# A change to a kernel

A Trainium2 kernel in Tile. Each change is traced through the code before it is run; then its result is given, and at the end why.

## The inputs

From the reference program:

~~~python
D_MODEL = 1024
BATCH = 1
SEQ = 512
DEPTH = 2
N_EVEN = (DEPTH + 1) // 2
N_ODD = DEPTH // 2
D_A = D_MODEL // 2
D_B = D_MODEL // 2
CONV_A = 31
CONV_B = 3
D_IN_EVEN = 2 * D_A + 3 * D_B
D_RNN = D_MODEL
RNN_BLOCK = 256
RNN_HEADS = D_RNN // RNN_BLOCK
CONV_C = 4
LRU_C = 8.0
N_EXPERTS = 16
N_EXPERT_GROUPS = 4
EXPERTS_PER_GROUP = N_EXPERTS // N_EXPERT_GROUPS
TOP_K = 2
D_EXPERT = D_MODEL
MOE_BLOCK = 128
LN_EPS = 1e-5
ALPHA = (2.0 * DEPTH) ** 0.25
BETA = (8.0 * DEPTH) ** -0.25
kernel_name = "hybrid_conformer_shortconv_rglru_grouped_moe_deepnorm"
_drawn_inputs = setup_inputs
def setup_inputs(seed: int = 0) -> dict:
    key = jax.random.key(seed)
    ks = jax.random.split(key, 26)
    nrm = lambda k, shape, s: jax.random.normal(k, shape, jnp.float32) * s
    a0 = jax.random.uniform(ks[19], (N_ODD, D_RNN), jnp.float32, 0.9, 0.999)
    s0 = a0 ** (1.0 / LRU_C)
    lam = jnp.log(s0) - jnp.log1p(-s0)
    return {
        "x": nrm(ks[0], (BATCH, SEQ, D_MODEL), 1.0),
        "ln1_g": 1.0 + nrm(ks[1], (DEPTH, D_MODEL), 0.02),
        "ln1_b": nrm(ks[2], (DEPTH, D_MODEL), 0.02),
        "ln2_g": 1.0 + nrm(ks[3], (DEPTH, D_MODEL), 0.02),
        "ln2_b": nrm(ks[4], (DEPTH, D_MODEL), 0.02),
        "even_w_in": nrm(ks[5], (N_EVEN, D_MODEL, D_IN_EVEN), D_MODEL ** -0.5),
        "even_a_dw": nrm(ks[6], (N_EVEN, CONV_A, D_A), CONV_A ** -0.5),
        "even_a_dw_b": nrm(ks[7], (N_EVEN, D_A), 0.02),
        "even_a_ln_g": 1.0 + nrm(ks[8], (N_EVEN, D_A), 0.02),
        "even_a_ln_b": nrm(ks[9], (N_EVEN, D_A), 0.02),
        "even_b_dw": nrm(ks[10], (N_EVEN, CONV_B, D_B), CONV_B ** -0.5),
        "even_w_out": nrm(ks[11], (N_EVEN, D_A + D_B, D_MODEL), BETA * (D_A + D_B) ** -0.5),
        "odd_w_in": nrm(ks[12], (N_ODD, D_MODEL, 2 * D_RNN), D_MODEL ** -0.5),
        "odd_c_dw": nrm(ks[13], (N_ODD, CONV_C, D_RNN), CONV_C ** -0.5),
        "odd_c_dw_b": nrm(ks[14], (N_ODD, D_RNN), 0.02),
        "odd_w_gate_a": nrm(ks[15], (N_ODD, RNN_HEADS, RNN_BLOCK, RNN_BLOCK), RNN_BLOCK ** -0.5),
        "odd_b_gate_a": nrm(ks[16], (N_ODD, RNN_HEADS, RNN_BLOCK), 0.02),
        "odd_w_gate_x": nrm(ks[17], (N_ODD, RNN_HEADS, RNN_BLOCK, RNN_BLOCK), RNN_BLOCK ** -0.5),
        "odd_b_gate_x": nrm(ks[18], (N_ODD, RNN_HEADS, RNN_BLOCK), 0.02),
        "odd_lam": lam,
        "odd_w_out": nrm(ks[20], (N_ODD, D_RNN, D_MODEL), BETA * D_RNN ** -0.5),
        "w_router": nrm(ks[21], (D_MODEL, N_EXPERTS), D_MODEL ** -0.5),
        "b_router": nrm(ks[22], (N_EXPERTS,), 0.01),
        "moe_w1": nrm(ks[23], (DEPTH, N_EXPERTS, D_MODEL, D_EXPERT), D_MODEL ** -0.5),
        "moe_w3": nrm(ks[24], (DEPTH, N_EXPERTS, D_MODEL, D_EXPERT), D_MODEL ** -0.5),
        "moe_w2": nrm(ks[25], (DEPTH, N_EXPERTS, D_EXPERT, D_MODEL), BETA * D_EXPERT ** -0.5),
    }
def setup_inputs(seed=0):
    import zlib
    import numpy as np
    out = dict(_drawn_inputs(seed))
    spreads = {}
    factors = {'even_a_ln_g': 3.03, 'even_a_ln_b': 4.335, 'odd_b_gate_a': 32.962, 'odd_b_gate_x': 8.0}
    for name, (base, spread) in spreads.items():
        noise = np.random.default_rng([zlib.crc32(name.encode()), seed]).standard_normal(out[name].shape)
        drawn = base * np.exp(spread * noise) if base else spread * noise
        out[name] = __import__('jax').numpy.asarray(drawn.astype(out[name].dtype))
    for name, factor in factors.items():
        out[name] = (out[name] * factor).astype(out[name].dtype)
    return out
~~~

## The kernel

This version passes the check below. Parts that the changes do not touch are left out, as marked.

~~~python
import math
from collections import deque
from contextlib import ExitStack
import concourse.bass as bass
import concourse.tile as tile
from concourse import mybir
from concourse.bass import ds
from concourse.masks import make_identity
from concourse._compat import with_exitstack
F32 = mybir.dt.float32
F32R = mybir.dt.float32r
BF = mybir.dt.bfloat16
I32 = mybir.dt.int32
AF = mybir.ActivationFunctionType
OP = mybir.AluOpType
AX = mybir.AxisListType
P = 128
T = 512
NT = T // P
D = 1024
KD = D // P
HALF = 512
E = 16
NG = 4
EPG = E // NG
EPS = 1e-5
ALPHA = 4.0 ** 0.25
LRU_C = 8.0
NV = 39
NW = 18
def pt(ap, p=P):
    return ap.rearrange("(k p) n -> p k n", p=p)
class Stream:
    def __init__(self, k, cap):
        self.k, self.cap = k, cap
        self.queue, self.live, self.ready = deque(), deque(), deque()
        self.lead = 0
        self.lo = k.nc.vector
    def plan(self, n, src):
        self.queue.append((n, src))
    def plan_cols(self, w, c):
        self.plan(KD, pt(w)[:, :, c * P:(c + 1) * P])
    def plan_rows(self, w, k):
        self.plan(1, pt(w)[:, k:k + 1])
    def plan_expert(self, w1, w3, w2):
        for h in range(2):
            for k in range(0, KD, 2):
                for w in (w1, w3):
                    self.plan(2, pt(w)[:, k:k + 2, h * HALF:(h + 1) * HALF])
        for k in range(KD):
            self.plan_rows(w2, k)
    def pump(self, cap=None):
        while self.queue and len(self.live) < (self.cap if cap is None else cap):
            n, src = self.queue.popleft()
            raw = self.k.V([P, n, D // n], F32, "raw")
            self.k.nc.sync.dma_start(raw, src)
            self.live.append((n, raw))
    def split(self):
        if not self.live:
            self.pump(1)
        n, raw = self.live.popleft()
        wh = self.k.V([P, n, D // n], F32R, "wh")
        wl = self.k.V([P, n, D // n], F32R, "wl")
        self.k.nc.scalar.activation(wh, raw, AF.Copy)
        self.lo.tensor_tensor(wl, raw, wh.bitcast(F32), op=OP.subtract)
        self.pump()
        return wh, wl
    def get(self):
        w = self.ready.popleft() if self.ready else self.split()
        self.ahead()
        return w
    def ahead(self):
        while len(self.ready) < self.lead and (self.live or self.queue):
            self.ready.append(self.split())
class Trunk:
    def __init__(self, ctx, tc, I, out, dbg=None):
        self.tc, self.nc, self.I, self.out = tc, tc.nc, I, out
        self.dbg = dbg or {}
        self.cp = ctx.enter_context(tc.tile_pool(name="consts", bufs=1))
        self.vp = ctx.enter_context(tc.tile_pool(name="vp", bufs=NV))
        self.wp = ctx.enter_context(tc.tile_pool(name="wp", bufs=NW))
        self.sp = ctx.enter_context(tc.tile_pool(name="small", bufs=3))
        self.pp = ctx.enter_context(tc.tile_pool(name="psum", bufs=8, space=bass.MemoryType.PSUM))
        self.n = 0
        self.kept = None
        self.ws = Stream(self, 4)
    def nm(self, s):
        self.n += 1
        return f"{s}{self.n}"
    def take(self, pool, shape, dt, s, tag):
        if self.kept is None:
            return pool.tile(list(shape), dt, name=self.nm(s), tag=tag)
        key = (tag, s, tuple(shape))
        if key not in self.kept:
            self.kept[key] = pool.tile(list(shape), dt, name=self.nm(s), tag=tag)
        return self.kept[key]
    def V(self, shape, dt=F32, s="v"):
        return self.take(self.vp, shape, dt, s, "v")
    def W(self, shape, dt=F32, s="w"):
        return self.take(self.wp, shape, dt, s, "w")
    def bank(self, shape=(P, HALF), s="b"):
        return self.take(self.pp, shape, F32, s, "b")
    def C(self, shape, dt=F32, s="c"):
        n = self.nm(s)
        return self.cp.tile(shape, dt, name=n, tag=n)
    def S(self, shape, dt=F32, s="s", bufs=3):
        return self.sp.tile(shape, dt, name=self.nm(s), tag=s, bufs=bufs)
    def hilo(self, hi, lo, src):
        self.nc.scalar.activation(hi, src, AF.Copy)
        self.nc.vector.tensor_tensor(lo, src, hi.bitcast(F32), op=OP.subtract)
    def consts(self):
        nc = self.nc
# ... lines 113 to 118 left out
        self.tri = self.C([P, P], BF)
        nc.gpsimd.affine_select(out=self.tri, in_=self.ones, pattern=[[1, P]], compare_op=OP.is_gt,
                                fill=0.0, base=0, channel_multiplier=-1)
        it = self.C([P, P], F32)
        nc.gpsimd.iota(it, pattern=[[1, P]], base=0, channel_multiplier=0,
                       allow_small_or_imprecise_dtypes=True)
        self.iota = self.C([P, P], BF)
        nc.vector.tensor_copy(self.iota, it)
        ip = self.C([P, 1], F32)
        nc.gpsimd.iota(ip, pattern=[[0, 1]], base=0, channel_multiplier=1,
                       allow_small_or_imprecise_dtypes=True)
        self.dum = self.C([P, 2], F32)
# ... lines 131 to 135 left out
        for t in range(NT):
            nc.gpsimd.memset(self.aux[:, t, :, 0:1], float(t))
        nc.vector.tensor_copy(self.aux[:, :, :, 1:2].rearrange("p t e o -> p (t e o)"),
                              ip[:, 0:1].broadcast_to([P, NT * E]))
        nc.gpsimd.memset(self.aux[:, :, :, 2:3], 1.0)
        self.mhalf = self.C([P, 8], F32)
        nc.vector.memset(self.mhalf, -0.5)
        self.wr = self.C([P, KD, E], F32)
        nc.gpsimd.dma_start(self.wr, pt(self.I["w_router"]))
        self.br = self.C([P, E], F32)
        br = self.I["b_router"]
        nc.gpsimd.dma_start(self.br, bass.AP(tensor=br.tensor, offset=br.offset, ap=[[0, P], [1, E]]))
    def param_rows(self, rows, width, q):
        src = self.V([P, 1024], F32, "prow")
        self.nc.vector.memset(src[:, 0:width], 0.0)
        o = 0
        for r in rows:
            q.dma_start(src[o:o + r.shape[0], 0:width], r)
            o += r.shape[0]
        return src, width, o
    def channel_params(self, src, width, n):
        nc = self.nc
        res = self.C([P, width // P, n])
        for c0 in range(0, width // P, 4):
            ps = self.bank([P, 4, P], "pp")
            for c in range(4):
                nc.tensor.transpose(ps[:, c], src[:, (c0 + c) * P:(c0 + c + 1) * P], self.ident)
            nc.vector.tensor_copy(res[:, c0:c0 + 4, :], ps[:, :, 0:n])
        return res
    def bcast_rows(self, vec, s):
        t = self.V([P, D], F32, s)
        self.nc.scalar.dma_start(t, bass.AP(tensor=vec.tensor, offset=vec.offset, ap=[[0, P], [1, D]]))
        return t
    def stats(self, parts):
        nc = self.nc
        st = self.S([P, 2, 6], F32, "bst")
        for h, q in enumerate(parts):
            nc.vector.bn_stats(st[:, h], q)
        mv = self.S([P, 5], F32, "mv", bufs=4)
        nc.vector.bn_aggr(mv[:, 0:2], st[:, 0:len(parts)])
        nc.vector.tensor_scalar(mv[:, 2:3], mv[:, 1:2], EPS, None, op0=OP.add)
        nc.gpsimd.tensor_tensor(mv[:, 3:4], mv[:, 2:3], self.mhalf[:, 0:1], op=OP.pow)
        return mv
    def halves(self, z):
        return [z[:, h * HALF:(h + 1) * HALF] for h in range(2)]
    def layer_norm(self, o, z, g, b):
        nc = self.nc
        mv = self.stats(self.halves(z))
        nc.vector.scalar_tensor_tensor(o, z, mv[:, 0:1], g, op0=OP.subtract, op1=OP.mult)
        nc.vector.scalar_tensor_tensor(o, o, mv[:, 3:4], b, op0=OP.mult, op1=OP.add)
    def turn_half(self, xs):
        res = []
        for b in range(KD // 2):
            ps = self.bank([P, 2, 2 * P], "xp")
            for j in range(2):
                for t, x in enumerate(xs):
                    self.nc.tensor.transpose(ps[:, j, t * P:(t + 1) * P],
                                             x[:, (2 * b + j) * P:(2 * b + j + 1) * P], self.ident)
            res.append(ps)
        return res
    def scaled(self, ps, b, gb, on_act):
        nc = self.nc
        v = self.W([P, 2, 2 * P], F32, "xv")
        for j in range(2):
            g = gb[:, 2 * b + j]
            if on_act:
                nc.scalar.activation(v[:, j], ps[:, j], AF.Identity, bias=g[:, 1:2], scale=g[:, 0:1])
            else:
                nc.vector.tensor_scalar(v[:, j], ps[:, j], g[:, 0:1], g[:, 1:2], op0=OP.mult, op1=OP.add)
        return v
    def split_half(self, xT, src, b, half):
        c = slice(half * 2 * P, (half + 1) * 2 * P)
        if b not in xT:
            xT[b] = [self.V([P, 2, T], F32R, "xT") for _ in range(2)]
        hi, lo = xT[b]
        self.hilo(hi[:, :, c], lo[:, :, c], src)
    def pairs_in(self, xT):
        return [(xT[k // 2][0][:, k % 2], xT[k // 2][1][:, k % 2]) for k in range(KD)]
    def mm3(self, ps, pairs):
        nc = self.nc
        n = len(pairs)
        for i, ((ah, al), (bh, bl)) in enumerate(pairs):
            nc.tensor.matmul(ps, ah, bh, start=(i == 0), stop=False)
            nc.tensor.matmul(ps, ah, bl, start=False, stop=False)
        for i, ((ah, al), (bh, bl)) in enumerate(pairs):
            nc.tensor.matmul(ps, al, bh, start=False, stop=(i == n - 1))
    def project_in(self, xT, w):
        wh, wl = w
        ps = self.bank()
        self.mm3(ps, [((wh[:, k], wl[:, k]), xT[k]) for k in range(KD)])
        return ps
    def out_begin(self, korder):
        self.wo, self.wo_left, self.po = {}, list(korder), {}
    def out_weights(self, n):
        for _ in range(min(n, len(self.wo_left))):
            self.wo[self.wo_left.pop(0)] = self.ws.get()
    def out_part(self, t, ks, mix, first, last):
        nc = self.nc
        if first:
            self.po[t] = [self.bank(), self.bank()]
        for i, k in enumerate(ks):
            while k not in self.wo:
                self.out_weights(1)
            mh, ml = mix(k, t)
            wh, wl = self.wo[k]
            for a, w in ((mh, wh), (ml, wh), (mh, wl)):
                for h in range(2):
                    nc.tensor.matmul(self.po[t][h], a, w[:, 0, h * HALF:(h + 1) * HALF],
                                     start=(first and i == 0 and a is mh and w is wh),
                                     stop=(last and i == len(ks) - 1 and w is wl))
    def out_finish(self, t, x, g, b):
        nc = self.nc
        z = self.V([P, D], F32, "z")
        for h, ps in enumerate(self.po.pop(t)):
            sl = slice(h * HALF, (h + 1) * HALF)
            nc.vector.scalar_tensor_tensor(z[:, sl], x[:, sl], ALPHA, ps, op0=OP.mult, op1=OP.add)
        self.layer_norm(z, z, g, b)
        return z
    def plan_even(self):
        self.order0 = []
        for i in range(4):
            self.order0 += [i, 4 + i]
        for i in range(4):
            self.order0 += [12 + i, 16 + i, 8 + i]
        ks = self.korder(0)
        for idx, c in enumerate(self.order0):
            self.ws.plan_cols(self.I["even_w_in"][0], c)
            if idx >= 16:
                for _ in range(2):
                    self.ws.plan_rows(self.I["even_w_out"][0], ks.pop(0))
    def korder(self, layer):
        return list(range(KD)) if layer else [4, 5, 6, 7, 0, 1, 2, 3]
    def conv_mixer(self, xT, prm):
        nc, ws = self.nc, self.ws
        W_A, B_A, W_B = 0, 31, 34
        self.out_begin(self.korder(0))
        self.mixb, self.conv = {}, {}
        todo, active = deque(), []
        def conv_v(i, av):
            acc = self.bank(s="cv")
            nc.vector.tensor_scalar(acc, av, prm[:, i, W_A + 30:W_A + 31], prm[:, i, B_A:B_A + 1],
                                    op0=OP.mult, op1=OP.add)
            yield
            for s in range(1, 31):
                nc.vector.scalar_tensor_tensor(acc[:, s:], av[:, 0:T - s], prm[:, i, 30 - s:31 - s],
                                               acc[:, s:], op0=OP.mult, op1=OP.add)
                yield
            sb = self.W([P, T], F32, "cacc")
            nc.scalar.activation(sb, acc, AF.Copy)
            self.conv[i] = sb
        def conv_g(i, av):
            acc = self.W([P, T], F32, "cacc")
            nc.scalar.activation(acc, av, AF.Identity, bias=prm[:, i, B_A:B_A + 1],
                                 scale=prm[:, i, W_A + 30:W_A + 31])
            self.conv[i] = acc
            for s in range(1, 31):
                tmp = self.W([P, T], F32, "ctmp")
                nc.scalar.activation(tmp[:, 0:T - s], av[:, 0:T - s], AF.Copy, scale=prm[:, i, 30 - s:31 - s])
                nc.gpsimd.tensor_tensor(acc[:, s:], acc[:, s:], tmp[:, 0:T - s], op=OP.add)
                yield
        def taps(n):
            while n > 0 and (active or todo):
                while todo and len(active) < 2:
                    active.append(todo.popleft())
                g = active.pop(0)
                try:
                    next(g)
                    active.append(g)
                    n -= 1
                except StopIteration:
                    pass
        side = None
        pend = {}
        for idx, c in enumerate(self.order0):
            ws.lo = nc.vector if idx < 3 else nc.gpsimd
            if idx == 14:
                ws.cap = 6
            ps = self.project_in(xT, ws.get())
            if idx >= 16:
                self.out_weights(2)
            if c < 4:
                pend["val"] = ps
            elif c < 8:
                i = c - 4
                av = self.W([P, T], F32, "av")
                nc.scalar.activation(av, ps, AF.Sigmoid)
                nc.vector.tensor_tensor(av, av, pend.pop("val"), op=OP.mult)
                if i == 0:
                    side = conv_g(i, av)
                else:
                    todo.append(conv_v(i, av))
            elif c >= 16:
                i = c - 16
                cx = pend.pop("c")
                nc.vector.tensor_tensor(cx, cx, ps, op=OP.mult)
                y = self.W([P, T], F32, "by")
                nc.vector.tensor_scalar(y, cx, prm[:, i, W_B + 2:W_B + 3], None, op0=OP.mult)
                for s in (1, 2):
                    nc.vector.scalar_tensor_tensor(y[:, s:], cx[:, 0:T - s], prm[:, i, W_B + 2 - s:W_B + 3 - s],
                                                   y[:, s:], op0=OP.mult, op1=OP.add)
                pend["y"] = y
            elif c >= 12:
                pend["c"] = self.W([P, T], F32, "cc")
                nc.scalar.activation(pend["c"], ps, AF.Copy)
            else:
                i = c - 8
                y = pend.pop("y")
                nc.vector.tensor_tensor(y, y, ps, op=OP.mult)
                m = self.V([P, 2, T], F32R, "mixb")
                self.hilo(m[:, 0], m[:, 1], y)
                self.mixb[4 + i] = m
            taps(6)
            for _ in range(2):
                if side is not None and next(side, 0) == 0:
                    side = None
        while side is not None:
            if next(side, 0) == 0:
                side = None
        taps(10 ** 6)
    def even_out(self, prm, x_src, g, b):
        nc = self.nc
        G_A, BE_A = 32, 33
        nt, am = {}, {}
        def norm(t):
            ps = self.bank()
            for i in range(4):
                nc.tensor.transpose(ps[:, i * P:(i + 1) * P], self.conv[i][:, t * P:(t + 1) * P], self.ident)
            mv = self.stats([ps])
            nt[t] = self.W([P, HALF], F32, "nt")
            nc.vector.tensor_scalar(nt[t], ps, mv[:, 0:1], mv[:, 3:4], op0=OP.subtract, op1=OP.mult)
        def back(t):
            ps = self.bank([P, 4, P])
            for i in range(4):
                nc.tensor.transpose(ps[:, i], nt[t][:, i * P:(i + 1) * P], self.ident)
            sl = self.W([P, 4, P], F32, "sl")
            for i in range(4):
                nc.scalar.activation(sl[:, i], ps[:, i], AF.Silu,
                                     bias=prm[:, i, BE_A:BE_A + 1], scale=prm[:, i, G_A:G_A + 1])
            am[t] = self.V([P, 2, 4, P], F32R, "mixa")
            self.hilo(am[t][:, 0], am[t][:, 1], sl)
        def mix(k, t):
            if k < 4:
                return am[t][:, 0, k], am[t][:, 1, k]
            return tuple(self.mixb[k][:, j, t * P:(t + 1) * P] for j in range(2))
        A, B = [0, 1, 2, 3], [4, 5, 6, 7]
        x1 = {}
        def finish(t):
            x1[t] = self.out_finish(t, x_src(t), g, b)
        self.out_part(0, B, mix, True, False)
        self.out_part(1, B, mix, True, False)
# ... lines 386 to 393 left out
        back(2)
        finish(0)
        back(3)
        self.out_part(1, A, mix, False, True)
        finish(1)
        self.out_part(2, A, mix, False, True)
        self.router_tile(0, x1.pop(0))
        finish(2)
        self.out_part(3, B, mix, True, False)
        self.router_tile(1, x1.pop(1))
        self.out_part(3, A, mix, False, True)
        self.router_tile(2, x1.pop(2))
        finish(3)
        self.router_tile(3, x1.pop(3), True)
    def plan_odd(self):
        I, ws = self.I, self.ws
        w_in = I["odd_w_in"][0]
        for c in (8, 9):
            ws.plan_cols(w_in, c)
        for hp in range(2):
            for w in (I["odd_w_gate_a"], I["odd_w_gate_x"]):
                ws.plan(4, w[0][2 * hp:2 * hp + 2].rearrange("h (k p) n -> p (h k) n", p=P))
            for c in ((10, 11, 12) if hp == 0 else (13, 14, 15)):
                ws.plan_cols(w_in, c)
        for c in range(8):
            ws.plan_cols(w_in, c)
        for k in self.korder(1):
            ws.plan_rows(I["odd_w_out"][0], k)
    def lru_scale(self, lam):
        nc, n = self.nc, KD
        t = self.C([P, 8, n])
        nc.vector.tensor_scalar(t[:, 0], lam, -1.0, None, op0=OP.mult)
        nc.vector.tensor_tensor(t[:, 1], t[:, 0], lam, op=OP.min)
        nc.vector.memset(t[:, 2], math.e)
        nc.gpsimd.tensor_tensor(t[:, 3], t[:, 2], t[:, 1], op=OP.pow)
        nc.vector.tensor_scalar(t[:, 4], t[:, 3], 2.0, None, op0=OP.add)
        nc.vector.reciprocal(t[:, 4], t[:, 4])
        nc.vector.tensor_tensor(t[:, 4], t[:, 3], t[:, 4], op=OP.mult)
        nc.vector.tensor_tensor(t[:, 5], t[:, 4], t[:, 4], op=OP.mult)
        nc.vector.memset(t[:, 6], 1.0 / 19.0)
        for c in range(17, 0, -2):
            nc.vector.tensor_tensor(t[:, 6], t[:, 6], t[:, 5], op=OP.mult)
            nc.vector.tensor_scalar(t[:, 6], t[:, 6], 1.0 / c, None, op0=OP.add)
        nc.vector.tensor_tensor(t[:, 6], t[:, 6], t[:, 4], op=OP.mult)
        nc.vector.tensor_scalar(t[:, 7], t[:, 0], 0.0, LRU_C / 2, op0=OP.max, op1=OP.mult)
        nc.vector.scalar_tensor_tensor(t[:, 7], t[:, 6], LRU_C, t[:, 7], op0=OP.mult, op1=OP.add)
        return t[:, 7]
    def rglru_mixer(self, xT, prm, lsc):
        nc, ws, v = self.nc, self.ws, self.nc.vector
        W_C, B_C, B_GA, B_GX = 0, 4, 5, 6
        hs, self.mixo = {}, {}
        xc, xch = {}, {}
        wg = {}
        work = deque()
        def recurrence(h, tp, sq, t1):
            hv = self.V([P, 2, T], F32, "hv")
            for i in range(2):
                aa = self.W([P, T], F32, "aa")
                v.tensor_scalar(tp[i], tp[i], 1.0, None, op0=OP.add)
                v.reciprocal(tp[i], tp[i])
                yield 3.7
                v.tensor_scalar(aa, tp[i], 2.0, -1.0, op0=OP.mult, op1=OP.add)
                v.tensor_tensor(tp[i], tp[i], sq[i], op=OP.mult)
                v.tensor_tensor(t1[i], t1[i], tp[i], op=OP.mult)
                yield 1.6
                v.tensor_tensor_scan(hv[:, i], aa, t1[i], 0.0, op0=OP.mult, op1=OP.add)
                hs[2 * h + i] = hv[:, i]
                yield 1.1
        def spend(budget, until=None):
            while work and (until not in hs if until is not None else budget > 0):
                c = next(work[0], None)
                if c is None:
                    work.popleft()
                else:
                    budget -= c
        def gates(h):
            tp, sq, t1 = [], [], []
            for i in range(2):
                j = 2 * h + i
                got = []
                for w, bias in ((wg[h // 2][0], B_GA), (wg[h // 2][1], B_GX)):
                    wh, wl = w
                    c0, k0 = i * P, 2 * (h % 2)
                    ps = self.bank()
                    self.mm3(ps, [((wh[:, k0 + q, c0:c0 + P], wl[:, k0 + q, c0:c0 + P]), xch[2 * h + q])
                                  for q in range(2)])
                    s = self.W([P, T], F32, "gt")
                    nc.scalar.activation(s, ps, AF.Sigmoid, bias=prm[:, j, bias:bias + 1])
                    got.append(s)
                nc.scalar.activation(got[0], got[0], AF.Tanh, scale=lsc[:, j:j + 1])
                nc.gpsimd.tensor_tensor(got[1], got[1], xc.pop(j), op=OP.mult)
                tp.append(got[0])
                t1.append(got[1])
            for i in range(2):
                s = self.W([P, T], F32, "sq")
                nc.scalar.activation(s, tp[i], AF.Sqrt, scale=4.0)
                sq.append(s)
            work.append(recurrence(h, tp, sq, t1))
        for idx, c in enumerate(list(range(8, 16)) + list(range(8))):
            if c in (10, 13):
                wg[len(wg)] = (ws.get(), ws.get())
            ps = self.project_in(xT, ws.get())
            if c >= 8:
                j = c - 8
                x = self.W([P, T], F32, "xc")
                v.tensor_scalar(x, ps, prm[:, j, W_C + 3:W_C + 4], prm[:, j, B_C:B_C + 1],
                                op0=OP.mult, op1=OP.add)
                for s in range(1, 4):
                    v.scalar_tensor_tensor(x[:, s:], ps[:, 0:T - s], prm[:, j, W_C + 3 - s:W_C + 4 - s],
                                           x[:, s:], op0=OP.mult, op1=OP.add)
                xc[j] = x
                m = self.V([P, 2, T], F32R, "xch")
                self.hilo(m[:, 0], m[:, 1], x)
                xch[j] = (m[:, 0], m[:, 1])
                spend(4.0)
                if j >= 3 and j % 2 == 1:
                    gates(j // 2 - 1)
            else:
                if c == 0:
                    gates(3)
                    wg.clear()
                    ws.cap = 3
                    self.out_begin(self.korder(1))
                y = self.W([P, T], F32, "gy")
                nc.scalar.activation(y, ps, AF.Gelu_apprx_tanh)
                spend(0, until=c)
                v.tensor_tensor(y, y, hs[c], op=OP.mult)
                m = self.V([P, 2, T], F32R, "mixo")
                self.hilo(m[:, 0], m[:, 1], y)
                self.mixo[c] = m
                spend(3.0)
    def odd_out(self, x_src, g, b):
        def mix(k, t):
            return tuple(self.mixo[k][:, j, t * P:(t + 1) * P] for j in range(2))
        ks = self.korder(1)
        x1 = {}
        for t in range(NT):
            self.out_part(t, ks[:6], mix, True, False)
            if t:
                self.router_tile(t - 1, x1.pop(t - 1))
            self.out_part(t, ks[6:], mix, False, True)
            x1[t] = self.out_finish(t, x_src(t), g, b)
        self.router_tile(NT - 1, x1.pop(NT - 1), True)
    def router_begin(self):
        self.lg = self.bank([P, NT, E], "lg")
        self.x1d = self.tc.dram_tile([T, D], F32, name=self.nm("x1d"))
        self.acc = self.tc.dram_tile([T + P, D], F32, name=self.nm("acc"))
    def router_tile(self, t, x1, last=False):
        nc = self.nc
        nc.gpsimd.dma_start(self.x1d[t * P:(t + 1) * P], x1)
        xT = self.V([P, KD, P], F32, "x1T")
        for h in range(2):
            ps = self.bank()
            for i in range(4):
                k = 4 * h + i
                nc.tensor.transpose(ps[:, i * P:(i + 1) * P], x1[:, k * P:(k + 1) * P], self.ident)
            o = xT[:, 4 * h:4 * h + 4].rearrange("p k n -> p (k n)")
            if h and last:
                nc.vector.tensor_copy(o, ps)
            else:
                nc.scalar.activation(o, ps, AF.Copy)
        for k in range(KD):
            nc.tensor.matmul(self.lg[:, t], xT[:, k], self.wr[:, k], start=(k == 0), stop=(k == KD - 1))
        ax = self.V([P, D], F32, "ax")
        nc.scalar.activation(ax, x1, AF.Copy, scale=ALPHA)
        nc.gpsimd.dma_start(self.acc[t * P:(t + 1) * P], ax)
        if t == 0:
            nc.gpsimd.dma_start(self.acc[T:T + P], ax)
    def route(self):
        nc, v = self.nc, self.nc.vector
        G4 = NT * NG
        def s(n, w=None, dt=F32):
            nm = self.nm("rt")
            return self.sp.tile([P, NT, n] if w is None else [P, n, w], dt, name=nm, tag=f"rt{n}_{w}_{dt}",
                                bufs={E: 8, 1: 8}.get(n if w is None else 0, 3))
        def b(ap, n):
            return ap.broadcast_to([P, ap.shape[1], n])
        def first_max(x, n):
            m = s(1)
            v.tensor_reduce(m, x, axis=AX.X, op=OP.max)
            eq = s(n)
            v.tensor_tensor(eq, x, b(m, n), op=OP.is_equal)
            v.tensor_tensor(eq, eq, self.desc[:, None, 0:n].broadcast_to([P, NT, n]), op=OP.mult)
            q = s(1)
            v.tensor_reduce(q, eq, axis=AX.X, op=OP.max)
            v.tensor_tensor(eq, eq, b(q, n), op=OP.is_equal)
            return m, eq
        L = s(E)
        v.tensor_tensor(L, self.lg, self.br[:, None, :].broadcast_to([P, NT, E]), op=OP.add)
        m = s(1)
        v.tensor_reduce(m, L, axis=AX.X, op=OP.max)
        v.tensor_tensor(L, L, b(m, E), op=OP.subtract)
        th = s(E)
        nc.scalar.activation(th, L, AF.Tanh, scale=0.5)
# ... lines 588 to 608 left out
        def bg(x):
            return x.rearrange("p t g -> p (t g)")[:, :, None].broadcast_to([P, G4, EPG])
        v.tensor_tensor(pmg, pg, bg(sel), op=OP.mult)
        v.tensor_tensor(pmg, pmg, bg(off), op=OP.add)
        m1, a1 = first_max(pm, E)
        v.scalar_tensor_tensor(pm, a1, -4.0, pm, op0=OP.mult, op1=OP.add)
        m2, a2 = first_max(pm, E)
        A = s(E)
        v.tensor_tensor(A, a1, a2, op=OP.add)
        ab = s(E, None, BF)
        v.tensor_copy(ab, A)
        ps = self.bank([P, 2, NT, E], "ps")
# ... lines 621 to 625 left out
        self.pos = self.S([P, NT, E], F32, "pos", bufs=2)
# ... lines 627 to 633 left out
        v.tensor_tensor(a1, a1, b(m1, E), op=OP.mult)
        v.tensor_tensor(a2, a2, b(m2, E), op=OP.mult)
        v.tensor_tensor(a1, a1, a2, op=OP.add)
# ... lines 637 to 655 left out
    def slots(self, cols):
        nc, v = self.nc, self.nc.vector
        n = len(cols)
        ps = self.bank([P, n, 6], "sl")
        for i, (pos, aux) in enumerate(cols):
            S = self.W([P, NT, P], BF, "S")
# ... lines 662 to 677 left out
    def gather(self, slot):
        xe = self.V([P, D], F32, "xe")
        self.nc.gpsimd.indirect_dma_start(
            out=xe, out_offset=None, in_=self.x1d[:, :],
            in_offset=bass.IndirectOffsetOnAxis(ap=slot[0], axis=0))
        return xe
    def expert_in(self, xe):
        nc = self.nc
        th = self.V([P, KD, P], F32R, "xeh")
        tl = self.V([P, KD, P], F32R, "xel")
        for h in range(2):
            ps = self.bank([P, 4, P])
            for i in range(4):
                k = 4 * h + i
                nc.tensor.transpose(ps[:, i], xe[:, k * P:(k + 1) * P], self.ident)
            self.hilo(th[:, 4 * h:4 * h + 4], tl[:, 4 * h:4 * h + 4], ps)
        return th, tl
    def mm_unit(self, pss, stat, w, first, last):
        nc = self.nc
        wh, wl = w
        n = len(stat)
        for a, q, end in ((0, wh, False), (1, wh, False), (0, wl, True)):
            for i in range(n):
                for j, ps in enumerate(pss):
                    nc.tensor.matmul(ps, stat[i][a], q[:, i, j * HALF:(j + 1) * HALF],
                                     start=(first and i == 0 and a == 0 and not end),
                                     stop=(last and i == n - 1 and end))
    def expert(self, xeT, get, hook):
        nc = self.nc
        th, tl = xeT
        xs = [(th[:, k], tl[:, k]) for k in range(KD)]
        hts, hm = {}, {}
        def hidden(h, p1, p3):
            s = self.W([P, HALF], F32, f"hs{h}")
            nc.scalar.activation(s, p1, AF.Silu)
            nc.vector.tensor_tensor(s, s, p3, op=OP.mult)
            hm[h] = s
        def turn(h):
            ps = self.bank([P, 4, P])
            for i in range(4):
                nc.tensor.transpose(ps[:, i], hm[h][:, i * P:(i + 1) * P], self.ident)
            m = self.V([P, 2, 4, P], F32R, f"ht{h}")
            self.hilo(m[:, 0], m[:, 1], ps)
            for i in range(4):
                hts[4 * h + i] = (m[:, 0, i], m[:, 1, i])
# ... lines 723 to 740 left out
        return ys
    def scatter(self, ys, slot):
        nc = self.nc
        y = self.V([P, D], F32, "y")
        for h in range(2):
            nc.scalar.activation(y[:, h * HALF:(h + 1) * HALF], ys[h], AF.Identity, scale=slot[2])
        nc.gpsimd.indirect_dma_start(
            out=self.acc[:, :], out_offset=bass.IndirectOffsetOnAxis(ap=slot[1], axis=0),
            in_=y, in_offset=None, compute_op=OP.add)
    def moe(self, layer):
        nc, tc = self.nc, self.tc
        slots, nxt = {}, {}
        def fill(es):
            for e, s in zip(es, self.slots([(self.pos[:, :, e], lambda t, e=e: self.aux[:, t, e])
                                            for e in es])):
                slots[e] = s
# ... lines 757 to 761 left out
        self.ws.cap = 24
        for e in range(E):
            if e == E - 1:
                with tc.If(self.nextra > 0):
# ... lines 766 to 770 left out
                    self.kept = None
            def hook(u):
                if u == 0 and e + 1 < E:
                    nxt["xe"] = self.gather(slots[e + 1])
                if u == 4 and e % 4 == 1 and e + 3 < E:
                    fill(list(range(e + 3, e + 7)))
                if u == 13 and e + 1 < E:
                    nxt[e + 1] = self.expert_in(nxt.pop("xe"))
                if e == E - 2:
                    if u == 0:
                        self.ws.cap = 8
                    if u == 20:
                        self.place_rows(slots[E - 1][3])
                if e == E - 1:
                    if u == 2:
                        self.base_begin()
                    if 10 <= u < 14:
                        self.base_split(u - 10)
                    if u == 21:
                        self.ws.lead = 0
# ... lines 791 to 803 left out
    def place_rows(self, tok):
        nc = self.nc
        it = self.W([P, T], F32, "it")
        nc.gpsimd.iota(it, pattern=[[1, T]], base=0, channel_multiplier=0, allow_small_or_imprecise_dtypes=True)
        self.place = self.W([P, T], F32R, "place")
        nc.vector.tensor_scalar(self.place, it, tok, None, op0=OP.is_equal)
    def base_begin(self):
        nc = self.nc
        self.bz, self.bs, self.bp = [], {}, {}
        for t in range(NT):
            z = self.V([P, D], F32, "az")
            nc.gpsimd.dma_start(z, self.acc[t * P:(t + 1) * P])
            self.bz.append(z)
    def base_split(self, t):
        z = self.bz[t]
        h, l = self.V([P, D], F32R, "azh"), self.V([P, D], F32R, "azl")
        self.hilo(h, l, z)
        self.bs[t] = (h, l)
        self.bz[t] = None
    def base_mm(self, t):
        self.bp[t] = [self.bank(), self.bank()]
        for h, ps in enumerate(self.bp[t]):
            for i, q in enumerate(self.bs[t]):
                self.nc.tensor.matmul(ps, self.identr, q[:, h * HALF:(h + 1) * HALF], start=(i == 0), stop=False)
    def total(self, t):
        if t not in self.bp:
            self.base_mm(t)
        pss = self.bp.pop(t)
        for i, q in enumerate(self.yhl):
            for h, ps in enumerate(pss):
                self.nc.tensor.matmul(ps, self.place[:, t * P:(t + 1) * P], q[:, h], start=False, stop=(i == 1))
        return pss
    def extra(self, layer, it):
        nc, v, I = self.nc, self.nc.vector, self.I
# ... lines 838 to 842 left out
        v.tensor_reduce(g[:, 1:2], f[:, 0], axis=AX.X, op=OP.max)
        v.tensor_tensor(g[:, 2:3], g[:, 1:2], it, op=OP.subtract)
        v.tensor_scalar(g[:, 2:3], g[:, 2:3], float(P), -float(P + 1), op0=OP.mult, op1=OP.add)
        v.tensor_scalar(it, it, 1.0, None, op0=OP.add)
# ... lines 847 to 851 left out
        t = self.S([P, NT, E], F32, "xp", bufs=1)
        v.scalar_tensor_tensor(t, self.pos, 1.0, f[:, 1:2].broadcast_to([P, NT, E]), op0=OP.add, op1=OP.mult)
        pos = self.S([P, NT], F32, "xpos", bufs=1)
        v.tensor_reduce(pos, t, axis=AX.X, op=OP.add)
        v.tensor_scalar(pos, pos, g[:, 2:3], None, op0=OP.add)
        ax = self.W([P, NT, 6, E], F32, "xax")
        v.tensor_tensor(ax.rearrange("p t c e -> p (t c) e"),
# ... lines 859 to 862 left out
        v.tensor_copy(a6, af)
        slot, = self.slots([(pos, lambda t: a6[:, t])])
        xe = self.gather(slot)
        st = Stream(self, 1)
        st.lead = 0
        st.plan_expert(*(I[n][layer][ds(er, 1)].rearrange("o k n -> (o k) n")
                         for n in ("moe_w1", "moe_w3", "moe_w2")))
        self.scatter(self.expert(self.expert_in(xe), st.get, lambda u: None), slot)
    def auxT(self):
        t = self.W([P, NT, 6, E], F32, "xat")
        for i in range(NT):
            self.nc.vector.tensor_copy(t[:, i], self.aux[:, i].rearrange("p e c -> p c e"))
        return t.rearrange("p t c e -> p (t c) e")
@with_exitstack
def build(ctx, tc, I, out, dbg=None, stop=None):
# ... lines 878 to 880 left out
    ws = k.ws
    xt = []
    for t in range(NT):
        x = k.V([P, D], F32, "x")
        nc.sync.dma_start(x, I["x"][0][t * P:(t + 1) * P])
        xt.append(x)
    k.plan_even()
    for layer in range(2):
# ... lines 889 to 895 left out
    k.consts()
    xT = {}
    for h in range(2):
        for b, ps in enumerate(k.turn_half(xt[2 * h:2 * h + 2])):
            k.split_half(xT, ps, b, h)
    xt = None
    xT = k.pairs_in(xT)
    prm = k.channel_params(*rows0)
    rows1 = k.param_rows([I["odd_c_dw"][0], I["odd_c_dw_b"], I["odd_b_gate_a"].rearrange("o h n -> o (h n)"),
                          I["odd_b_gate_x"].rearrange("o h n -> o (h n)"), I["odd_lam"],
                          I["ln2_g"][0:1], I["ln2_b"][0:1]], 1024, nc.gpsimd)
    g1 = k.bcast_rows(I["ln1_g"][0], "g1")
    b1 = k.bcast_rows(I["ln1_b"][0], "b1")
    k.router_begin()
    ws.cap, ws.lead = 14, 2
    k.conv_mixer(xT, prm)
    xT = None
    ws.lo = nc.vector
    prm1 = k.channel_params(*rows1)
    lsc = k.lru_scale(prm1[:, :, 7])
    def x_src(t):
        x = k.V([P, D], F32, "xr")
        nc.scalar.dma_start(x, I["x"][0][t * P:(t + 1) * P])
        return x
    k.even_out(prm, x_src, g1, b1)
    g1 = b1 = None
    ws.cap = 24
    ws.pump()
    k.route()
    k.moe(0)
    x2d = tc.dram_tile([T, D], F32, name="x2d")
    xT, ns, mvs, turned = {}, [], [], []
    gb = prm1[:, :, 8:10]
    def normalise(t):
        mv, pss = mvs[t]
        nc.vector.scalar_tensor_tensor(mv[:, 4:5], mv[:, 0:1], -1.0, mv[:, 3:4], op0=OP.mult, op1=OP.mult)
        n = k.V([P, D], F32, "n2")
        for q, ps in zip(k.halves(n), pss):
            nc.scalar.activation(q, ps, AF.Identity, bias=mv[:, 4:5], scale=mv[:, 3:4])
        nc.scalar.dma_start(x2d[t * P:(t + 1) * P], n)
        ns.append(n)
    for t in range(NT + 1):
        if t < NT:
            pss = k.total(t)
            if t == 0:
                k.base_mm(NT - 1)
            mvs.append((k.stats(pss), pss))
        if t:
            normalise(t - 1)
    ws.lead, ws.lo = 2, nc.gpsimd
    ws.ahead()
    for h in range(2):
        turned.append(k.turn_half(ns[2 * h:2 * h + 2]))
    for b in range(KD // 2):
        v1 = k.scaled(turned[1][b], b, gb, False)
        k.split_half(xT, k.scaled(turned[0][b], b, gb, True), b, 0)
        k.split_half(xT, v1, b, 1)
    ns = mvs = turned = None
    xT = k.pairs_in(xT)
    g2 = k.bcast_rows(I["ln2_g"][0], "g2")
    b2 = k.bcast_rows(I["ln2_b"][0], "b2")
    g1 = k.bcast_rows(I["ln1_g"][1], "g1")
    b1 = k.bcast_rows(I["ln1_b"][1], "b1")
    k.router_begin()
    ws.lo, ws.cap = nc.gpsimd, 5
    k.rglru_mixer(xT, prm1, lsc)
    xT = None
    ws.lo = nc.vector
    def x_src(t):
        x = k.V([P, D], F32, "xr")
        nc.scalar.dma_start(x, x2d[t * P:(t + 1) * P])
        nc.gpsimd.tensor_tensor(x, x, g2, op=OP.mult)
        nc.gpsimd.tensor_tensor(x, x, b2, op=OP.add)
        return x
    k.odd_out(x_src, g1, b1)
    g1 = b1 = g2 = b2 = None
    ws.cap = 24
    ws.pump()
    k.route()
    k.moe(1)
    g2 = k.bcast_rows(I["ln2_g"][1], "g2")
    b2 = k.bcast_rows(I["ln2_b"][1], "b2")
    for t in range(NT):
        pss = k.total(t)
        mv = k.stats(pss)
        z = k.V([P, D], F32, "z2")
        for h, q in enumerate(k.halves(z)):
            nc.vector.scalar_tensor_tensor(q, pss[h], mv[:, 0:1], k.halves(g2)[h], op0=OP.subtract, op1=OP.mult)
        nc.vector.scalar_tensor_tensor(z, z, mv[:, 3:4], b2, op0=OP.mult, op1=OP.add)
        nc.sync.dma_start(out[0][t * P:(t + 1) * P], z)
_INS = ['x', 'ln1_g', 'ln1_b', 'ln2_g', 'ln2_b', 'even_w_in', 'even_a_dw', 'even_a_dw_b', 'even_a_ln_g',
        'even_a_ln_b', 'even_b_dw', 'even_w_out', 'odd_w_in', 'odd_c_dw', 'odd_c_dw_b', 'odd_w_gate_a',
        'odd_b_gate_a', 'odd_w_gate_x', 'odd_b_gate_x', 'odd_lam', 'odd_w_out', 'w_router', 'b_router',
        'moe_w1', 'moe_w3', 'moe_w2']
_OUT = ((1, 512, 1024), 'float32')
def kernel(**inputs):
# ... lines 992 to 998 left out
    for name in _INS:
        a = _np.ascontiguousarray(inputs[name])
        arrays[f"in_{name}_dram"] = a
        aps[name] = nc.dram_tensor(f"in_{name}_dram", a.shape, _mybir.dt.from_np(a.dtype), kind="ExternalInput").ap()
    shape, dtype = _OUT
    out = nc.dram_tensor("out_0_dram", shape, _mybir.dt.from_np(_np.dtype(dtype)), kind="ExternalOutput").ap()
# ... lines 1005 to 1009 left out
~~~

## The check

Each version is built for the chip and then run in the instruction-level simulator with its race detector on. The run must end, and the outputs must be finite and agree with the reference within bounds. A version can fail by a data race, a semaphore race, a deadlock, NaN or inf, wrong values, a read of memory that it has not written, or a refusal by the build. The simulator fills memory that was never written with NaN and refuses most reads of bytes that still belong to an earlier tile. Tile gives a tile its slot at its first write; tiles of one tag take their slots in the order in which the code first writes them, while other ready work may be reordered; a deadlock over slots is found when the kernel is built.

## Change 1, to the kernel above

~~~diff
--- before.py
+++ after.py
@@ -35,7 +35,7 @@
         self.k, self.cap = k, cap
         self.queue, self.live, self.ready = deque(), deque(), deque()
         self.lead = 0
-        self.lo = k.nc.vector
+        self.low(k.nc.vector)
     def plan(self, n, src):
         self.queue.append((n, src))
     def plan_cols(self, w, c):
@@ -62,9 +62,12 @@
         wh = self.k.V([P, n, D // n], F32R, "wh")
         wl = self.k.V([P, n, D // n], F32R, "wl")
         self.k.nc.scalar.activation(wh, raw, AF.Copy)
-        self.lo.tensor_tensor(wl, raw, wh.bitcast(F32), op=OP.subtract)
+        self.lo[0].tensor_tensor(wl, raw, wh.bitcast(F32), op=OP.subtract)
+        self.lo.rotate(-1)
         self.pump()
         return wh, wl
+    def low(self, *engines):
+        self.lo = deque(engines)
     def get(self):
         w = self.ready.popleft() if self.ready else self.split()
         self.ahead()
@@ -307,7 +310,8 @@
         side = None
         pend = {}
         for idx, c in enumerate(self.order0):
-            ws.lo = nc.vector if idx < 3 else nc.gpsimd
+            if idx in (0, 3):
+                ws.low(nc.gpsimd if idx else nc.vector)
             if idx == 14:
                 ws.cap = 6
             ps = self.project_in(xT, ws.get())
@@ -407,17 +411,21 @@
         self.router_tile(3, x1.pop(3), True)
     def plan_odd(self):
         I, ws = self.I, self.ws
+        self.order1 = ("x0 a0 x1 i0 x2 g0 x3 y0 x4 g1 a1 x5 y1 i1 x6 g2 y2 x7 o y3 g3 o y4 o y5 o y6 o y7").split()
         w_in = I["odd_w_in"][0]
-        for c in (8, 9):
-            ws.plan_cols(w_in, c)
-        for hp in range(2):
-            for w in (I["odd_w_gate_a"], I["odd_w_gate_x"]):
-                ws.plan(4, w[0][2 * hp:2 * hp + 2].rearrange("h (k p) n -> p (h k) n", p=P))
-            for c in ((10, 11, 12) if hp == 0 else (13, 14, 15)):
-                ws.plan_cols(w_in, c)
-        for c in range(8):
-            ws.plan_cols(w_in, c)
-        for k in self.korder(1):
+        ks = self.korder(1)
+        for s in self.order1:
+            n = int(s[1:] or 0)
+            if s[0] == "x":
+                ws.plan_cols(w_in, KD + n)
+            elif s[0] == "y":
+                ws.plan_cols(w_in, n)
+            elif s[0] in "ai":
+                w = I["odd_w_gate_a" if s[0] == "a" else "odd_w_gate_x"][0]
+                ws.plan(4, w[2 * n:2 * n + 2].rearrange("h (k p) n -> p (h k) n", p=P))
+            elif s[0] == "o":
+                ws.plan_rows(I["odd_w_out"][0], ks.pop(0))
+        for k in ks:
             ws.plan_rows(I["odd_w_out"][0], k)
     def lru_scale(self, lam):
         nc, n = self.nc, KD
@@ -438,13 +446,13 @@
         nc.vector.tensor_scalar(t[:, 7], t[:, 0], 0.0, LRU_C / 2, op0=OP.max, op1=OP.mult)
         nc.vector.scalar_tensor_tensor(t[:, 7], t[:, 6], LRU_C, t[:, 7], op0=OP.mult, op1=OP.add)
         return t[:, 7]
-    def rglru_mixer(self, xT, prm, lsc):
+    def rglru_mixer(self, xT, prm, lsc, hook):
         nc, ws, v = self.nc, self.ws, self.nc.vector
         W_C, B_C, B_GA, B_GX = 0, 4, 5, 6
         hs, self.mixo = {}, {}
         xc, xch = {}, {}
         wg = {}
-        work = deque()
+        ys, work = {}, deque()
         def recurrence(h, tp, sq, t1):
             hv = self.V([P, 2, T], F32, "hv")
             for i in range(2):
@@ -459,13 +467,26 @@
                 v.tensor_tensor_scan(hv[:, i], aa, t1[i], 0.0, op0=OP.mult, op1=OP.add)
                 hs[2 * h + i] = hv[:, i]
                 yield 1.1
-        def spend(budget, until=None):
-            while work and (until not in hs if until is not None else budget > 0):
-                c = next(work[0], None)
-                if c is None:
-                    work.popleft()
+        def finish(c):
+            y = ys.pop(c)
+            v.tensor_tensor(y, y, hs.pop(c), op=OP.mult)
+            m = self.V([P, 2, T], F32R, "mixo")
+            self.hilo(m[:, 0], m[:, 1], y)
+            self.mixo[c] = m
+        def spend(budget):
+            while budget > 0:
+                c = len(self.mixo)
+                if c in ys and c in hs:
+                    finish(c)
+                    budget -= 1.2
+                elif work:
+                    cost = next(work[0], None)
+                    if cost is None:
+                        work.popleft()
+                    else:
+                        budget -= cost
                 else:
-                    budget -= c
+                    break
         def gates(h):
             tp, sq, t1 = [], [], []
             for i in range(2):
@@ -489,40 +510,40 @@
                 nc.scalar.activation(s, tp[i], AF.Sqrt, scale=4.0)
                 sq.append(s)
             work.append(recurrence(h, tp, sq, t1))
-        for idx, c in enumerate(list(range(8, 16)) + list(range(8))):
-            if c in (10, 13):
-                wg[len(wg)] = (ws.get(), ws.get())
-            ps = self.project_in(xT, ws.get())
-            if c >= 8:
-                j = c - 8
+        self.out_begin(self.korder(1))
+        for pos, item in enumerate(self.order1):
+            kind, n = item[0], int(item[1:] or 0)
+            hook(item)
+            if kind == "x":
+                ps = self.project_in(xT, ws.get())
                 x = self.W([P, T], F32, "xc")
-                v.tensor_scalar(x, ps, prm[:, j, W_C + 3:W_C + 4], prm[:, j, B_C:B_C + 1],
+                v.tensor_scalar(x, ps, prm[:, n, W_C + 3:W_C + 4], prm[:, n, B_C:B_C + 1],
                                 op0=OP.mult, op1=OP.add)
                 for s in range(1, 4):
-                    v.scalar_tensor_tensor(x[:, s:], ps[:, 0:T - s], prm[:, j, W_C + 3 - s:W_C + 4 - s],
+                    v.scalar_tensor_tensor(x[:, s:], ps[:, 0:T - s], prm[:, n, W_C + 3 - s:W_C + 4 - s],
                                            x[:, s:], op0=OP.mult, op1=OP.add)
-                xc[j] = x
+                xc[n] = x
                 m = self.V([P, 2, T], F32R, "xch")
                 self.hilo(m[:, 0], m[:, 1], x)
-                xch[j] = (m[:, 0], m[:, 1])
-                spend(4.0)
-                if j >= 3 and j % 2 == 1:
-                    gates(j // 2 - 1)
-            else:
-                if c == 0:
-                    gates(3)
-                    wg.clear()
-                    ws.cap = 3
-                    self.out_begin(self.korder(1))
+                xch[n] = (m[:, 0], m[:, 1])
+                spend(1.5)
+            elif kind == "y":
+                ps = self.project_in(xT, ws.get())
                 y = self.W([P, T], F32, "gy")
                 nc.scalar.activation(y, ps, AF.Gelu_apprx_tanh)
-                spend(0, until=c)
-                v.tensor_tensor(y, y, hs[c], op=OP.mult)
-                m = self.V([P, 2, T], F32R, "mixo")
-                self.hilo(m[:, 0], m[:, 1], y)
-                self.mixo[c] = m
+                ys[n] = y
+                spend(4.0)
+            elif kind in "ai":
+                wg.setdefault(n, []).append(ws.get())
+            elif kind == "g":
+                gates(n)
+                if n % 2:
+                    wg.pop(n // 2)
                 spend(3.0)
-    def odd_out(self, x_src, g, b):
+            else:
+                self.out_weights(1)
+        spend(1000)
+    def odd_out(self, xs, g, b):
         def mix(k, t):
             return tuple(self.mixo[k][:, j, t * P:(t + 1) * P] for j in range(2))
         ks = self.korder(1)
@@ -532,7 +553,7 @@
             if t:
                 self.router_tile(t - 1, x1.pop(t - 1))
             self.out_part(t, ks[6:], mix, False, True)
-            x1[t] = self.out_finish(t, x_src(t), g, b)
+            x1[t] = self.out_finish(t, xs.pop(0), g, b)
         self.router_tile(NT - 1, x1.pop(NT - 1), True)
     def router_begin(self):
         self.lg = self.bank([P, NT, E], "lg")
@@ -910,7 +931,7 @@
     ws.cap, ws.lead = 14, 2
     k.conv_mixer(xT, prm)
     xT = None
-    ws.lo = nc.vector
+    ws.low(nc.vector)
     prm1 = k.channel_params(*rows1)
     lsc = k.lru_scale(prm1[:, :, 7])
     def x_src(t):
@@ -932,7 +953,6 @@
         n = k.V([P, D], F32, "n2")
         for q, ps in zip(k.halves(n), pss):
             nc.scalar.activation(q, ps, AF.Identity, bias=mv[:, 4:5], scale=mv[:, 3:4])
-        nc.scalar.dma_start(x2d[t * P:(t + 1) * P], n)
         ns.append(n)
     for t in range(NT + 1):
         if t < NT:
@@ -942,7 +962,8 @@
             mvs.append((k.stats(pss), pss))
         if t:
             normalise(t - 1)
-    ws.lead, ws.lo = 2, nc.gpsimd
+    ws.lead = 2
+    ws.low(nc.gpsimd)
     ws.ahead()
     for h in range(2):
         turned.append(k.turn_half(ns[2 * h:2 * h + 2]))
@@ -950,25 +971,34 @@
         v1 = k.scaled(turned[1][b], b, gb, False)
         k.split_half(xT, k.scaled(turned[0][b], b, gb, True), b, 0)
         k.split_half(xT, v1, b, 1)
-    ns = mvs = turned = None
-    xT = k.pairs_in(xT)
     g2 = k.bcast_rows(I["ln2_g"][0], "g2")
     b2 = k.bcast_rows(I["ln2_b"][0], "b2")
-    g1 = k.bcast_rows(I["ln1_g"][1], "g1")
-    b1 = k.bcast_rows(I["ln1_b"][1], "b1")
+    for t in range(NT):
+        nc.gpsimd.tensor_tensor(ns[t], ns[t], g2, op=OP.mult)
+        nc.gpsimd.tensor_tensor(ns[t], ns[t], b2, op=OP.add)
+        nc.gpsimd.dma_start(x2d[t * P:(t + 1) * P], ns[t])
+    ns = mvs = turned = g2 = b2 = None
+    xT = k.pairs_in(xT)
     k.router_begin()
-    ws.lo, ws.cap = nc.gpsimd, 5
-    k.rglru_mixer(xT, prm1, lsc)
+    ws.cap = 5
+    ws.low(nc.vector)
+    late = []
+    def hook(item):
+        if item == "x3":
+            ws.low(nc.gpsimd, nc.vector)
+        if item == "y4":
+            late.append(k.bcast_rows(I["ln1_g"][1], "g1"))
+            late.append(k.bcast_rows(I["ln1_b"][1], "b1"))
+        if item == "y5":
+            for t in range(NT):
+                x = k.V([P, D], F32, "xr")
+                nc.scalar.dma_start(x, x2d[t * P:(t + 1) * P])
+                late.append(x)
+    k.rglru_mixer(xT, prm1, lsc, hook)
     xT = None
-    ws.lo = nc.vector
-    def x_src(t):
-        x = k.V([P, D], F32, "xr")
-        nc.scalar.dma_start(x, x2d[t * P:(t + 1) * P])
-        nc.gpsimd.tensor_tensor(x, x, g2, op=OP.mult)
-        nc.gpsimd.tensor_tensor(x, x, b2, op=OP.add)
-        return x
-    k.odd_out(x_src, g1, b1)
-    g1 = b1 = g2 = b2 = None
+    ws.low(nc.vector)
+    k.odd_out(late[2:], late[0], late[1])
+    late.clear()
     ws.cap = 24
     ws.pump()
     k.route()
~~~

### Trace

**Step 1. The hunks, in order.**
- `Stream.lo` becomes a deque that `low()` sets and `split` rotates. It picks the engine that writes `wl` (tag "v").
- `conv_mixer`: `low` is called at idx 0 and 3 only.
- `plan_odd`: a new `order1` interleaves x, gate, y and five "o" rows.
- `rglru_mixer`: takes a `hook`, holds `ys`, and has a new `finish` and `spend`. `ws.cap = 3` at `c == 0` is gone, and `out_begin` moves to the front.
- `odd_out`: takes a list `xs` of tiles.
- build: `x2d` is written after the `g2`/`b2` multiply and add. `g1`, `b1` and four `xr` tiles (tag "v") are loaded inside the mixer. `ws.cap = 5` is set once.

**Step 2. Low engines.** `__init__` calls `self.low(k.nc.vector)`, so `self.lo[0]` exists before any split. All operands of that subtract are SBUF tiles, which GpSimd may read. `rotate(-1)` on one engine changes nothing; on two it alternates. In `conv_mixer`, idx 0 to 2 still give vector and later ones gpsimd. Whether a left-out line assigns `ws.lo` directly cannot be seen.

**Step 3. Does consumption match the plan?** The weight gets run as 0 x0, 1 a0, 2 x1, 3 i0, 4 x2, 5 x3, 6 y0, 7 x4, 8 a1, 9 x5, 10 y1, 11 i1, 12 x6, 13 y2, 14 x7, 15 o, 16 y3, 17 o, 18 y4, 19 o, 20 y5, 21 o, 22 y6, 23 o, 24 y7, then 25 to 27 for the last rows. The mixer loops over the same `order1`, and "g" takes no weight. `ks.pop(0)` and `wo_left.pop(0)` both go 0, 1, 2 and so on. The orders agree.

**Step 4. Are the gate inputs there in time?** g0 needs xch 0, 1 and a0, i0; x1 and i0 precede it. g1 needs x2, x3. g2 comes after x5, a1 and i1. g3 comes after x7. `wg.pop(n // 2)` happens after g1 and g3 only. Every read has an earlier writer.

**Step 5. `spend` by hand.** g0 spends 3.7. x3 spends 1.6. At y0 the scan (1.1) sets `hs[0]`, `finish(0)` costs 1.2, then 3.7. At y1 `finish(1)` runs. At y4 `finish(4)` runs, then 1.6, 1.1 (`hs[6]`) and 3.7. At y5 `finish(5)` runs, then 1.6 and 1.1 (`hs[7]`). y6 and y7 finish their own items. All eight `mixo` tiles exist after `spend(1000)`.

**Step 6. The `x2d` path.** `ns[t]` is read by the `turn_half` transposes before GpSimd overwrites it in place; Tile tracks that write-after-read. The store to `x2d` follows on the same tile, and the `xr` loads read a tracked DRAM tile. The old `x_src` did the same two operations after loading, so the values agree. The GpSimd operands are all in SBUF, which the Trainium skill requires, as GpSimd has no PSUM access.

**Step 7. Do the "v" slots suffice inside the mixer?** `NV = 39` is unchanged. From get(2) on, after get(i), items i+1 and i+2 are ready (four tiles) and raws i+3 to i+7 are live at cap 5.
- Just before y5's hook: xT 8, mixo 5, hv 2, wo 6, ready 4, raws 5, `g1`/`b1` 2, total 32. The four `xr` make 36. During get(20), the new pair makes 38.
- At y6, get(22): xT 8, mixo 6, hv 1, wo 8, pairs 22 and 23 (4), raws 5, late 6, total 38. `wh` is the 39th and `wl` the 40th. Is that a deadlock? No: y6's matmuls need only pair 22, already split, so they can run ahead and free two slots.
- At get(23) a pair is again over: xT 8, mixo 7, hv 1, wo 8, pairs 23 and 24 (4), raws 5, late 6 fill 39. y7's matmuls need only pair 24 and xT, all written. They run, releasing pair 24 and all eight xT tiles. The mixer gets through.

**Step 8. The slots in `odd_out`, t = 0.** `out_part(0, ks[:6])` needs k = 5 and does get(25). `ks[6:]` does get(26) and get(27). Each get calls `ahead()` with `lead` 2, then `pump()` with cap 5. After get(27):
- mixo: 8, one per k.
- wo: 8 rows × (`wh`, `wl`) = 16.
- `late`: `g1`, `b1` and four `xr` = 6.
- ready: items 28 and 29, 4 tiles.
- live raws: items 30 to 34, 5 tiles.

The sum is 8 + 16 + 6 + 4 + 5 = 39, every slot. Next is `z = self.V([P, D], F32, "z")` in `out_finish(0)`, the 40th.

**Step 9. Do items 28 to 34 exist?** Layer 1's expert weights follow the odd weights only if they are planned before this point. The planning lines in build are left out. But between `odd_out` and `ws.cap = 24`, `ws.pump()`, `k.route()`, printed in full, nothing plans anything, and that pump prefetches for `moe(1)`. The queue is therefore most likely already filled.

**Step 10. Can anything release a slot before `z` is written?**
- `xr[0]` is read by the very instruction that writes `z`; `xr[1..3]` serve later t.
- `g1` and `b1` are read after `z`.
- Ready tiles and raws wait for `moe(1)`, which follows routing of all four tiles.
- mixo and wo need the matmuls of t = 1, 2, 3. Those of t = 1 over `ks[:6]` can run ahead into `po[1]`. The banks of `po[2]` come after those of `router_tile(0)` under tag "b", and that tile's transposes read x1, which is `z`. So t = 2 never starts.

Nothing gives way: `z` waits for a slot, and every holder waits for `z`.

**Step 11. Comparison with the old count.** With `ws.cap = 3` and one `xr` at a time: mixo 8, wo 16, four rows of `g1`/`b1`/`g2`/`b2`, ready 4, raws 3, `xr` 1 = 36. `z` was the 37th, which fits. The change adds two raws and three `xr` and removes two rows: a net of three, giving 39 before `z`. This agrees with step 8.

**Step 12. Forecast.** Engine rotation, weight order, gate inputs and the `x2d` path close. The mixer's over-full moments resolve through matmuls whose inputs are already written. The first fault is the slot cycle at `z` in `odd_out` for t = 0, which holds on every schedule and which the build should find. The one unseen support is the planning of layer 1's experts.

Verdict before the run: it deadlocks (chance of passing: 6 in 100).

### Result

The version deadlocked.

~~~text
DeadlockException: Deadlock detected!
Tile z2075_8973 (needed by I-8974, InstTensorScalarPtr from kernel.py::254) is waiting for a slot of tag 'v' of pool 'vp' (bufs=39); all of that tag's slots are held by b12025_8718, g12024_8716, mixo1930_8249, mixo1964_8428, mixo1992_8566, mixo2008_8658, mixo2031_8754, mixo2045_8812, mixo2054_8859, mixo2063_8902, raw2057_8866, raw2060_8872, raw2068_8941, raw2071_8953, raw2074_8965, wh1987_8532, wh2000_8618, wh2021_8710, wh2033_8764, wh2046_8819, wh2055_8862, wh2058_8868, wh2066_8937, wh2069_8949, wh2072_8961, wl1988_8533, wl2001_8619, wl2022_8711, wl2034_8765, wl2047_8820, wl2056_8863, wl2059_ [cut]
If the tiles on a line above must be live at the same time, raise bufs= for their tag or give some of them another tag.
  line 1035, in kernel: with _tile.TileContext(nc) as tc:
~~~

## Trying a fix

Step 8 found this fault. z2075 is its z; the printed holders, cut inside the wl names, show b1, g1, eight mixo, five raw and ten wh, matching its 39 of bufs=39. The slip is the dropped `ws.cap = 3`; restoring it at y5 must release a slot.

~~~diff
--- before.py
+++ after.py
@@ -991,4 +991,5 @@
             late.append(k.bcast_rows(I["ln1_b"][1], "b1"))
         if item == "y5":
+            ws.cap = 3
             for t in range(NT):
                 x = k.V([P, D], F32, "xr")
~~~

The gets from y5 onward drain live raws from five to three. Before z the count becomes 8 + 16 + 6 + 4 + 3 = 37, so z is the 38th. Once xr[0] is released, z, x1T and ax reach at most 39, and x1T and ax drain by themselves. The mixer only gains room. The main risk is a fault behind this one, in left-out lines or in the moe(1) path, but that path is unchanged. Chance of passing: 88 in 100.

The patched version passed the check.

The run confirms that the patched version builds and passes the check; it was not run on a chip. The patch cures the fault for the check. It gives up two raws of prefetch from y5 on and keeps the rest of the change. The line alone before `k.odd_out` would by the code also serve: the three gets of `out_part` at t = 0 drain five raws to three. No run tested that.

## Why change 1 failed

The rule that decides the case is the one behind the message: a tile gets its slot at its first write, and the build deadlocks when every slot of the tag is held by a tile whose release waits for that write. Before the change `ws.cap = 3` and one `xr` at a time left room for `z` under the unchanged `NV = 39`.

On a chip. The build stops while the instructions are being ordered, so no program exists and nothing reaches a chip.

The trace in hindsight. The forecast before the first run was right: steps 8 and 10 decided it, and step 11's old count, with `z` as the 37th tile, holds too.

Step 9 rested on left-out planning lines. The message settles it: raws and ready pairs live beyond the last row show that expert weights were queued. Step 7's over-full moments are settled as well, since the build got past the mixer to `z`. Step 2 left open whether an unseen line assigns `ws.lo`; the patched version shows no trouble there.

To carry over. When a change moves loads earlier or drops a lower prefetch cap while `bufs` stays the same, add up every live tile of the tag at each first write that follows, including the pairs that `lead` splits ahead and the raws that `cap` keeps. Then ask whether any holder can be released before that write.
